# A change to a kernel

A Trainium2 kernel in Tile. Each change is traced through the code before it is run; then its result is given, and at the end why.

## The inputs

From the reference program:

~~~python
D_MODEL = 2048
BATCH = 1
SEQ = 128
DEPTH = 1
DEC_BATCH = 1
DEC_SEQ = 256
PAST_LEN = 128
GRID_W = 64
GLA_HEADS = 4
GLA_DK = 128
GLA_DV = 256
GLA_KEY_WIDTH = GLA_HEADS * GLA_DK
GLA_VAL_WIDTH = GLA_HEADS * GLA_DV
GLA_RANK = 16
GLA_TAU = 16.0
FOURIER_GROUPS = 4
FOURIER_GROUP_DIM = 256
FOURIER_WIDTH = FOURIER_GROUPS * FOURIER_GROUP_DIM
IN_COLS = 2 * GLA_KEY_WIDTH + 2 * GLA_VAL_WIDTH + 2 * GLA_RANK + FOURIER_WIDTH
FFN_HIDDEN = ((8 * D_MODEL + 3 * 256 - 1) // (3 * 256)) * 256
N_MOD = 6
EPS = 1e-6
kernel_name = "hybrid_gla_fnet_diffusion_step"
_drawn_inputs = setup_inputs
def setup_inputs(seed: int = 0) -> dict:
    key = jax.random.key(seed)
    ks = jax.random.split(key, 32)
    f32 = jnp.float32
    nrm = lambda i, shape, s: (jax.random.normal(ks[i], shape, f32) * s)
    gain = lambda i, shape: 1.0 + 0.05 * jax.random.normal(ks[i], shape, f32)
    st_shape = (DEC_BATCH, DEPTH, GLA_HEADS, GLA_DK, GLA_DV)
    return {
        'x_prompt': nrm(0, (BATCH, SEQ, D_MODEL), 1.0),
        'x_sample': nrm(1, (DEC_BATCH, DEC_SEQ, D_MODEL), 1.0),
        'state_gla_fwd': nrm(2, st_shape, 1.0),
        'state_gla_bwd': nrm(3, st_shape, 1.0),
        'c': nrm(4, (DEC_BATCH, D_MODEL), 1.0),
        'c_ctx': nrm(5, (D_MODEL,), 1.0),
        'w_ada': nrm(6, (DEPTH, D_MODEL, N_MOD * D_MODEL), D_MODEL ** -0.5),
        'b_ada': nrm(7, (DEPTH, N_MOD * D_MODEL), 0.02),
        'norm_pre_mix': gain(8, (DEPTH, D_MODEL)),
        'norm_post_mix': gain(9, (DEPTH, D_MODEL)),
        'norm_pre_ffn': gain(10, (DEPTH, D_MODEL)),
        'norm_post_ffn': gain(11, (DEPTH, D_MODEL)),
        'w_in': nrm(12, (DEPTH, D_MODEL, IN_COLS), D_MODEL ** -0.5),
        'w_a2_fwd': nrm(13, (DEPTH, GLA_RANK, GLA_KEY_WIDTH), GLA_RANK ** -0.5),
        'b_a_fwd': nrm(14, (DEPTH, GLA_KEY_WIDTH), 0.1),
        'w_a2_bwd': nrm(15, (DEPTH, GLA_RANK, GLA_KEY_WIDTH), GLA_RANK ** -0.5),
        'b_a_bwd': nrm(16, (DEPTH, GLA_KEY_WIDTH), 0.1),
        'gla_out_norm': gain(17, (DEPTH, GLA_HEADS, GLA_DV)),
        'w_br_gla': nrm(18, (DEPTH, GLA_VAL_WIDTH, D_MODEL), GLA_VAL_WIDTH ** -0.5),
        'w_br_four': nrm(19, (DEPTH, FOURIER_WIDTH, D_MODEL), FOURIER_WIDTH ** -0.5),
        'w_gate': nrm(20, (DEPTH, D_MODEL, 2 * D_MODEL), D_MODEL ** -0.5),
        'b_gate': nrm(21, (DEPTH, 2 * D_MODEL), 0.02),
        'w_out': nrm(22, (DEPTH, D_MODEL, D_MODEL), D_MODEL ** -0.5),
        'w_ffn_gate': nrm(23, (DEPTH, D_MODEL, FFN_HIDDEN), D_MODEL ** -0.5),
        'w_ffn_up': nrm(24, (DEPTH, D_MODEL, FFN_HIDDEN), D_MODEL ** -0.5),
        'w_ffn_down': nrm(25, (DEPTH, FFN_HIDDEN, D_MODEL), FFN_HIDDEN ** -0.5),
    }
def setup_inputs(seed=0):
    import zlib
    import numpy as np
    out = dict(_drawn_inputs(seed))
    spreads = {}
    factors = {'state_gla_fwd': 6.813, 'state_gla_bwd': 6.951, 'gla_out_norm': 3.031, 'b_gate': 8.0}
    for name, (base, spread) in spreads.items():
        noise = np.random.default_rng([zlib.crc32(name.encode()), seed]).standard_normal(out[name].shape)
        drawn = base * np.exp(spread * noise) if base else spread * noise
        out[name] = __import__('jax').numpy.asarray(drawn.astype(out[name].dtype))
    for name, factor in factors.items():
        out[name] = (out[name] * factor).astype(out[name].dtype)
    return out
~~~

## The kernel

This version passes the check below. Parts that the changes do not touch are left out, as marked.

~~~python
import math
from contextlib import ExitStack
import numpy as np
import concourse.bass as bass
import concourse.tile as tile
from concourse import mybir
from concourse._compat import with_exitstack
from concourse.masks import make_identity
F32 = mybir.dt.float32
F32R = mybir.dt.float32r
U32 = mybir.dt.uint32
AF = mybir.ActivationFunctionType
ALU = mybir.AluOpType
PSUM = bass.MemoryType.PSUM
DRAM = bass.MemoryType.DRAM
ENG = mybir.EngineType
P = 128
D = 2048
KT = D // P
TC = 128
TL = 256
T = TC + TL
CH = 64
NH = 4
DK = 128
DV = 256
# ... lines 27 to 32 left out
G = 1024
XU = 2
GD = 256
C_TRI = 0
C_MASK = 512
C_SELS = 640
C_SELR = C_SELS + 2
C_COEF = C_SELR + 64
# ... lines 41 to 50 stand in the diff
    i = np.arange(P)[None, :]
    same = (j // CH) == (i // CH)
    c[:, 0:128] = (same & (j <= i)) / TAU
    c[:, 128:256] = (same & (j >= i)) / TAU
    c[:, 256:384] = (j > i) / TAU
    c[:, 384:512] = (j < i) / TAU
    jc, ic = j % CH, np.arange(CH)[None, :]
    c[:, C_MASK : C_MASK + CH] = jc <= ic
    c[:, C_MASK + CH : C_MASK + 2 * CH] = jc >= ic
    r = np.arange(P)
    for k in range(2):
        c[:, C_SELS + k] = (r % 32) == k
        c[:, C_SELR + 32 * k + k] = 1.0
    rest = ((r >= 32) & (r < 64)) | (r == 97)
    c[:, C_COEF] = rest
    c[:, C_COEF + 1] = np.where(rest, -1, 1)
    c[:, C_SEL3 : C_SEL3 + 96] = (r[:, None] % 32) == (np.arange(96) % 32)[None, :]
# ... lines 68 to 86 stand in the diff
    nc = tc.nc
    PE, ACT, DVE, POOL, SP = nc.tensor, nc.scalar, nc.vector, nc.gpsimd, nc.sync
    ctx.enter_context(nc.allow_non_contiguous_dma(reason="small column loads"))
    const = ctx.enter_context(tc.tile_pool(name="const", bufs=1))
    actp = ctx.enter_context(tc.tile_pool(name="actp", bufs=1))
    wp = ctx.enter_context(tc.tile_pool(name="wp", bufs=4))
    dram = ctx.enter_context(tc.tile_pool(name="dram", bufs=1, space=DRAM))
    cond = const.tile([P, KT, 2], F32, name="cond")
    SP.dma_start(cond, a["cond"])
    spad = const.tile([P, KT, 32], F32, name="spad")
    POOL.memset(spad, 0.0)
    eps_t = const.tile([P, 1], F32, name="eps_t")
    ones = const.tile([P, P], F32, name="ones")
    POOL.memset(eps_t, EPS)
    POOL.memset(ones, 1.0)
    ident = const.tile([P, P], F32, name="ident")
    make_identity(nc, ident)
    cols = const.tile([P, 6, KT], F32, name="cols_b")
    norms = const.tile([P, 4, KT], F32, name="norms")
    bgate = const.tile([P, 32], F32, name="bgate")
    gnorm = const.tile([P, 8], F32, name="gnorm")
    mods = const.tile([P, 6, KT, 2], F32, name="mods")
    bsc1 = const.tile([P, 2, KT], F32, name="bsc1")
    msx = const.tile([P, 3], F32, name="msx")
    coef = const.tile([P, 32], F32, name="coef")
    selr = const.tile([P, 64], F32, name="selr")
    tmp1 = const.tile([P, 1], F32, name="tmp1")
    ctx.enter_context(tc.manual_schedule(engines={ENG.PE, ENG.Activation, ENG.DVE, ENG.Pool}))
    segs = ((0, TC, 0), (TC, T, 1))
    def alloc_A():
        return tuple(actp.tile([P, KT, T], F32R, tag=f"A_{n}", name=f"A_{n}") for n in ("hi", "lo"))
    def alloc_r(t, name):
        return tuple(actp.tile([P, 8, T], F32R, tag=f"{t}_{n}", name=f"{name}_{n}") for n in ("hi", "lo"))
    def halves(t):
        tl = [actp.tile([P, 8, T], F32, tag=f"{t}_{n}", name=f"{t}{n}") for n in ("hi", "lo")]
        return lambda k: tl[k // 8][:, k % 8, :], tl
    def two(w, i):
        return [w[i, 0], w[i, 1]]
    srcs = [a["w_v"][k] for k in range(KT)]
    for i in range(XU, 8):
# ... lines 127 to 144 stand in the diff
            srcs += two(a["w_in"], 8 + i)
        elif b == "b":
            folded.add(len(srcs))
            srcs.append(a["w_br_four"][i])
        else:
            srcs.append(a["w_br_gla"][i])
    for i in range(KT):
        srcs += two(a["w_out"], i)
    HEAD = 3
# ... lines 154 to 156 left out
    first = [two(a["w_" + kind], j) for kind, _, j in ffn_order[:HEAD]]
    srcs += [f[g] for g in range(2) for f in first]
    for kind, _, j in ffn_order[HEAD:]:
        srcs += two(a["w_" + kind], j)
    srcs = iter(enumerate(srcs))
    raws, ready = [], []
    def load(raw=None):
        n, src = next(srcs, (0, None))
        if src is not None:
            if raw is None:
# ... lines 167 to 173 stand in the diff
        w = raw.rearrange("p (g i c) -> p i g c", g=4, i=2)
        DVE.tensor_add(ws[:, 0], w[:, 0], w[:, 1])
# ... lines 176 to 196 stand in the diff
    def settle():
        if half_done:
            half_done.pop()()
    def push(at=None, eng=DVE, hold=False):
        load()
        split(at, eng, hold)
    def take():
        return ready.pop(0)
    def grab(hold=False):
        w = take()
        push(hold=hold)
        return w
    def step(side):
        if side is not None:
            next(side, None)
    def gemm(dst, w, x, kts, n=P, n0=0, k0=0, first=True, last=True):
        for k in range(kts):
            for j, (wi, xi) in enumerate(((0, 0), (0, 1), (1, 0))):
                PE.matmul(
                    dst, w[wi][:, k * n + n0 : k * n + n0 + P], x[xi][:, k0 + k, :],
                    start=first and k == 0 and j == 0, stop=last and k == kts - 1 and j == 2,
                )
    def products(w, todo, by_tile=False):
        order = [(x, y) for x in ((0, 1),) for y in todo] if by_tile else [((0,), y) for y in todo] + [((1,), y) for y in todo]
        for ws, (dst, stat, mov, first, last) in order:
            for w_ in ws:
                for m in range(2):
                    for x_ in range(2 - w_):
                        PE.matmul(
                            dst, stat[x_][m], mov(w[w_], m),
                            start=first and w_ == m == x_ == 0, stop=last and w_ == m == 1,
                        )
    def mov_gu(w, m):
        return w.rearrange("p (n k c) -> p n k c", n=FC, k=2)[:, :, m, :]
    def proj(pool, x, dst, side=None):
        p = pool.tile([P, T], F32, tag="mm", name="pmm")
        for g in range(2):
            gemm(p, grab(), x, 8, k0=8 * g, first=g == 0, last=g == 1)
            if g:
                dst(p)
            step(side)
    def paced(gen, rate):
        due = 0.0
        while True:
            due += rate[0]
            while due >= 1.0:
                due -= 1.0
                if next(gen, 1) is not None:
                    return
            yield
    def split_act(hi, lo, src):
        ACT.copy(hi, src)
        DVE.tensor_sub(lo, src, hi.bitcast(F32))
# ... lines 250 to 257 left out
        for _ in range(n):
            PE.matmul(dst, ones, spad.rearrange("p a b -> p (a b)")[:, 0:T], start=True, stop=True)
    def rsqrt(dst, src, scale):
        ACT.activation(dst, src, AF.Sqrt, bias=eps_t[:, 0:1], scale=scale)
        DVE.reciprocal(dst, dst)
    def rows(pool, dst, r, bufs=2):
# ... lines 264 to 266 left out
        PE.matmul(dst, ones, dg, start=True, stop=True)
    hT = alloc_A()
    psm = ctx.enter_context(tc.tile_pool(name="psm", bufs=3, space=PSUM))
    pss = ctx.enter_context(tc.tile_pool(name="pss", bufs=5, space=PSUM))
    with ExitStack() as s:
# ... lines 272 to 283 left out
        def split_w(kb, defer):
            hi, lo = (wp.tile([P, G], F32R, tag=n, name=n, bufs=4) for n in ("whi", "wlo"))
            hi, lo = hi[:, 0 : XU * P], lo[:, 0 : XU * P]
            raw = xraw.pop(kb)
# ... lines 288 to 314 left out
        pv = [psm.tile([P, 512], F32, tag="mm", name="pv") for _ in range(3)]
        pv += [pss.tile([P, 512], F32, tag="side", name="pv") for _ in range(3)]
        pgm = pss.tile([P, 512], F32, tag="side", name="pgm")
        pgv, pmod = pgm[:, 0:256], pgm[:, 256:512]
        px = pss.tile([P, T], F32, tag="side", name="px")
# ... lines 320 to 329 left out
        def vprod(kb, w, parts, ts=range(3)):
# ... lines 331 to 336 left out
            for j, t, g in order:
                x_, w_ = js[j]
# ... lines 339 to 344 left out
        def flush(acc, first, dst=None, bank=px):
# ... lines 346 to 349 left out
        def xprod(u, kb, w, bank=px):
            def mm():
                for j, (x_, w_) in enumerate(passes(w)):
                    PE.matmul(bank, w_[:, u * P : (u + 1) * P], hT[x_][:, kb, :], start=j == 0, stop=j == 2)
            return mm, lambda dst=None: flush(xacc[u], kb == 0, dst, bank)
        def lrprod(kb):
            def mm():
# ... lines 357 to 360 left out
            return mm, lambda dst=None: flush(lracc, kb == 0, dst)
# ... lines 362 to 388 left out
        for kb in range(KT):
# ... lines 390 to 397 left out
            todo = []
# ... lines 399 to 474 left out
        qk = actp.tile([P, 8, T], F32, tag="C_hi", name="qk")
# ... lines 476 to 478 left out
        push()
        vr = [actp.tile([P, 3, 1024], F32R, tag=t, name="vr") for t in ("B_hi", "B_lo")]
        for t in range(3):
            vprod(KT - 1, prev[0], range(3), (t,))
            if t < XU:
                mm, fl = xprod(t, KT - 1, prev[1])
                mm()
                fl(qk[:, t, :])
            for g in range(2):
                cs = slice(512 * g, 512 * g + 512)
                split_act(vr[0][:, t, cs], vr[1][:, t, cs], pv[2 * t + g])
            if t:
                push()
    adap = ctx.enter_context(tc.tile_pool(name="adap", bufs=1))
    def ada_rest(todo):
        for m in todo:
            for half in range(2):
                acc = adap.tile([P, 2, 1024], F32, tag="adacc", name="adacc")
                for k in range(KT):
                    w = adap.tile([P, 1024], F32, tag="adaw", name="adaw", bufs=2)
                    SP.dma_start(w, a["w_ada"][m - 2, half, k])
                    for c in range(2):
                        if k == 0:
                            DVE.tensor_scalar_mul(acc[:, c, :], w, spad[:, k, c : c + 1])
                        else:
                            DVE.scalar_tensor_tensor(
                                acc[:, c, :], w, spad[:, k, c : c + 1], acc[:, c, :], op0=ALU.mult, op1=ALU.add,
                            )
                    yield
                yield
                pr = pss.tile([P, 256], F32, tag="side", name="pr")
# ... lines 510 to 516 left out
                ACT.copy(ev, pr)
                yield
                pt = pss.tile([P, 2, P], F32, tag="side", name="ptm")
                for b in range(2):
                    PE.transpose(pt[:, b, :], ev[:, b * P : (b + 1) * P], ident)
                src = pt.rearrange("p b (j r) -> p j b r", r=32)
                mh = mods[:, m, 8 * half : 8 * half + 8, :]
                for c in range(2):
                    DVE.tensor_copy(mh[:, :, c].rearrange("p (j b) -> p j b", b=2), src[:, :, :, c])
                bc = lambda v: v[:, 8 * half : 8 * half + 8].unsqueeze(2).to_broadcast([P, 8, 2])
                DVE.tensor_add(mh, mh, bc(bsc1[:, 1, :] if m == 4 else cols[:, m, :]))
# ... lines 528 to 533 stand in the diff
        return qk[:, h:8:4, t * P : (t + 1) * P]
    rate = [1.0]
    ada_gen = ada_rest((2, 3, 4))
    ada = paced(ada_gen, rate)
    with ExitStack() as s:
        pg = s.enter_context(tc.tile_pool(name="pg", bufs=1))
        cg = actp.tile([P, 8 * T], F32R, tag="C_lo", name="cg")
        tri, a2, lr = cg[:, 0:512], cg[0:98, 768:1792], cg[0:98, 7 * T : 8 * T]
        part = pg.tile([P, 512], F32R, name="a2part")
        raw3 = [pg.tile([P, 768], F32, tag=t, name="raw3") for t in ("la", "lah", "lal")]
        SP.dma_start(raw3[0][:, 0:640], a["consts"][:, 0:640])
        SP.dma_start(raw3[0][:, 640:736], a["consts"][:, C_SEL3 : C_SEL3 + 96])
        for c in range(2):
            src = a["a2"][:, 512 * c : 512 * c + 512]
            for n in range(3):
                SP.dma_start(raw3[1 + c][32 * n : 32 * n + 32, 0:512], src[0:32])
            SP.dma_start(raw3[1 + c][96:98, 0:512], src[32:33].to_broadcast([2, 512]))
        mask = pg.tile([P, 2, CH], U32, name="mask")
        ss = pg.tile([P, 3, 4], F32, name="ss")
# ... lines 553 to 556 left out
        def gla():
            def split2(tags, src):
                out = [pg.tile([P, src.shape[1], src.shape[2]], F32R, tag=t, name="part") for t in tags]
                split_act(*out, src)
                return out
            def mm3(dst, w, x, first, last):
                for j, (wi, xi) in enumerate(((0, 0), (0, 1), (1, 0))):
                    PE.matmul(dst, w[wi], x[xi], start=first and j == 0, stop=last and j == 2)
            for h in range(NH):
                vh = [[v[:, t, h * DV : (h + 1) * DV] for v in vr] for t in range(3)]
                kr = pss.tile([P, 3, P], F32, tag="side", name="kr")
                for t in range(3):
                    PE.transpose(kr[:, t, :], kT[:, h, t * P : (t + 1) * P], ident)
                krs = pg.tile([P, 3, P], F32, tag="krs", name="krs")
                ACT.copy(krs, kr)
                att = pg.tile([P, 3, P], F32, tag="att", name="att")
                POOL.memset(att, 0.0)
                s0 = []
                for d in range(2):
                    s0.append(pg.tile([P, 1, DV], F32, tag=f"s0{d}", name="s0"))
                    SP.dma_start(s0[d], a["s0"][d, h])
                yield
                qin, kin, kcr, kout, dec = [], [], [], [], []
                z = [pss.tile([P, n, 2, P], F32, tag="side", name="z") for n in (2, 1)]
# ... lines 581 to 586 left out
                la = pg.tile([P, 3, 2, P], F32, tag="la", name="la")
# ... lines 588 to 594 left out
                lah, lal = (pg.tile([P, 3, 2, P], F32R, tag=t, name=t) for t in ("lah", "lal"))
# ... lines 596 to 600 left out
                for d in range(2):
                    bT = pss.tile([P, T], F32, tag="side", name="bT")
# ... lines 603 to 608 left out
                    sx = pss.tile([P, 2, P], F32, tag="side", name="sx")
# ... lines 610 to 623 left out
                    last = 0 if d else CH - 1
# ... lines 625 to 638 left out
                for d in range(2):
                    ats.append(pss.tile([P, 3, CH], F32, tag="side", name="at"))
                    for c in range(6):
                        cs = slice(c * CH, (c + 1) * CH)
                        PE.matmul(ats[d][hf(c), c // 2, :], kin[d][:, cs], qin[d][:, cs], start=True, stop=True)
                cr = pss.tile([P, 3, CH], F32, tag="side", name="cr")
# ... lines 645 to 670 left out
                apt = pg.tile([P, 2, 3, P], F32R, tag="la", name="ap")
# ... lines 672 to 680 left out
                for d in range(2):
                    for n in range(2):
                        t = n * (1 + d)
                        dl = pss.tile([P, DV], F32, tag="side", name="dl")
                        mm3(dl, [k[:, n, :] for k in kp[d]], vh[t], True, True)
                        new = pg.tile([P, 1, DV], F32, tag=f"S{d}{n}", name="S")
                        if n == 0:
                            ACT.copy(new[:, 0, :], dl)
                            SP.dma_start(o["s"][d, h], new)
                        else:
                            DVE.scalar_tensor_tensor(
                                new[:, 0, :], s0[d][:, 0, :], dec[d][1][:, 0:1], dl, op0=ALU.mult, op1=ALU.add,
                            )
                            S[d] = split2((f"Sh{d}", f"Sl{d}"), new)
                    yield
                for t in range(3):
                    po = pss.tile([P, DV], F32, tag="side", name="po")
# ... lines 698 to 702 left out
                    ACT.copy(on(t, h), po.rearrange("p (a b) -> p a b", a=2))
                    junk = pg.tile([P, DV], F32, tag="krs", name="junk")
                    ACT.activation(junk, po, AF.Square, accum_out=ss[:, t, h : h + 1])
                    yield
            rs = pg.tile([P, 3, 4], F32, name="rs")
            ACT.activation(rs, ss, AF.Sqrt, bias=eps_t[:, 0:1], scale=1.0 / DV)
            DVE.reciprocal(rs, rs)
            for t in range(3):
# ... lines 711 to 713 left out
                yield
        def keep(t, i):
            return lambda p: ACT.copy(t[:, i, :], p)
        for i in range(XU, 4):
            proj(psm, hT, keep(qT, i), ada)
        plr = pss.tile([P, T], F32, tag="side", name="plr")
        PE.matmul(plr[0:96, :], raw3[0][:, 640:736], qk[:, 7, :], start=True, stop=True)
        ACT.copy(lr[0:96], plr[0:96, :])
        DVE.tensor_sub(lr[64:96], plr[64:96, :], lr[64:96].bitcast(F32))
        POOL.memset(lr[96:98].bitcast(F32), 1.0)
        DVE.tensor_copy(tri, raw3[0][:, 0:512])
        DVE.tensor_copy(mask, raw3[0][:, C_MASK : C_MASK + 2 * CH].rearrange("p (a b) -> p a b", a=2))
        for c in range(2):
            dst = a2.rearrange("p (h d j) -> p d h j", d=2, j=P)[:, c]
            raw, up = (x.rearrange("p (h j) -> p h j", j=P) for x in (raw3[1 + c][0:98, 0:512], part[0:98]))
            ACT.copy(up, raw)
            DVE.tensor_scalar_mul(dst, up.bitcast(F32), coef[0:98, 1:2])
            DVE.scalar_tensor_tensor(dst, raw, coef[0:98, 0:1], dst.bitcast(F32), op0=ALU.mult, op1=ALU.add)
# ... lines 732 to 823 stand in the diff
                wr = pc.tile([P, n], F32, tag="ws", name="wr")
                POOL.memset(wr, 0.0)
                for g in range(4):
                    src = a["w_br_four"][8 * h : 8 * h + 8, 32 * g : 32 * g + 1, (2 * g + 1) * P : (2 * g + 2) * P]
                    SP.dma_start(
                        wr[g : g + 65 : 32, :].rearrange("p (i c) -> p i c", c=P),
                        src.rearrange("i p c -> p i c").to_broadcast([3, 8, P]),
                    )
                    if g % 2:
                        yield
                w = wn[:, n * h : n * h + n]
                ACT.copy(w, wr)
                DVE.tensor_sub(w[32:64], wr[32:64], w[32:64].bitcast(F32))
                yield
        df = dft()
        def side():
            while True:
                next(df, None)
                next(ada, None)
# ... lines 843 to 879 stand in the diff
            u = next(gorder, None)
            if u is not None:
                b, i = u
                g = pc.tile([P, T], F32, tag="gate", name="gate", bufs=4)
                SP.dma_start(g, gates_d[i + (16 if b == "b" else 0)])
                y = None
                if b == "a":
                    y = pc.tile([P, T], F32, tag="yb", name="yb", bufs=4)
                    SP.dma_start(y, four_d[i])
                gates[u] = g, y
                raw_gates.append(g)
            if raw_gates and (u is None or len(raw_gates) > 1):
                g = raw_gates.pop(0)
                ACT.activation(g, g, AF.Sigmoid)
        def gcol(p, i):
            pt = pss.tile([P, T], F32, tag="side", name="pt")
            for t in range(3):
                PE.transpose(pt[:, t * P : (t + 1) * P], on(t, i // 2)[:, i % 2, :], ident)
            g = pc.tile([P, T], F32, tag="gs", name="gs")
            ACT.activation(g, p, AF.Silu)
            DVE.scalar_tensor_tensor(g, g, gnorm[:, i : i + 1], pt, op0=ALU.mult, op1=ALU.mult)
            split_act(oT[0][:, i, :], oT[1][:, i, :], g)
        def four(i):
            w = grab(hold=True)
            d = pc.tile([P, 2, HT], F32, tag="fd", name="fd")
            y = pc.tile([P, T], F32, tag="yb", name="y", bufs=4)
            for m, x in enumerate((eT, dT)):
                pf = (pss if m else psm).tile([P, 512], F32, tag="side" if m else "mm", name="pf")
                for k in range(4):
                    c = slice(512 * m + k * P, 512 * m + (k + 1) * P)
                    PE.matmul(pf[:, 0 : 2 * HT], w[0][:, c], x[k], start=k == 0, stop=False)
                    PE.matmul(pf[:, 0:HT], w[1][:, c], x[k][:, 0:HT], start=False, stop=m == 1 and k == 3)
                if m == 0:
                    PE.matmul(pf[:, 0:HT], wn[0:96, i * P : (i + 1) * P], pnr[0:96], start=False, stop=True)
                ACT.copy(d[:, m], pf[:, HT : 2 * HT])
                DVE.tensor_add(d[:, m], d[:, m], pf[:, 0:HT])
            g, _ = gates.pop(("b", i))
            for lo, n, base in ((0, TC, 0), (TC, TL, HC)):
                h = n // 2
                DVE.tensor_add(y[:, lo : lo + h], d[:, 0, base : base + h], d[:, 1, base : base + h])
                DVE.tensor_sub(
                    y[:, lo + h : lo + n], d[:, 0, base + h : base : -1], d[:, 1, base + h : base : -1],
                )
# ... lines 923 to 929 stand in the diff
                if i == 1:
                    gate_of()
                proj(psm, hT, lambda p: gcol(p, i), sd)
                if i == 1:
# ... lines 934 to 939 stand in the diff
                    mT = alloc_A()
                p = psm.tile([P, T], F32, tag="mm", name="pmm")
                gemm(p, grab(hold=True), oT, 8)
                g, y = gates.pop((b, i))
                DVE.tensor_mul(g, g, p)
                DVE.tensor_add(y, y, g)
                settle()
                if late:
                    split_act(*late.pop())
                late.append((mT[0][:, i, :], mT[1][:, i, :], y))
                step(sd)
            gate_of()
        split_act(*late.pop())
    mg32, _ = halves("B")
    x1, x1t = halves("C")
    with ExitStack() as s:
        pe = s.enter_context(tc.tile_pool(name="pe", bufs=2))
        hid_of = lambda: tuple(
            pe.tile([P, FC, T], F32R, tag=f"hid_{n}", name=f"hid_{n}", bufs=1) for n in ("hi", "lo")
        )
        ep = [pe.tile([P, 512], F32, name=f"ep{n}", bufs=1) for n in range(6)]
        pd_stack = s.enter_context(ExitStack())
        pd = pd_stack.enter_context(tc.tile_pool(name="pd", bufs=2))
        for q in range(4):
            SP.dma_start(
# ... lines 965 to 967 left out
        qs = [pd.tile([P, T], F32, tag=f"qs{n}", name="qs", bufs=1) for n in range(3)]
        def add_sq(total, src, first):
            sq = total if first else pd.tile([P, T], F32, tag="sq", name="sq")
            ACT.activation(sq, src, AF.Square)
            return None if first else sq
        def wout(p, i):
            sq0 = add_sq(qs[0], p, i == 0)
            for lo, hi, c in segs:
                ACT.mul(mg32(i)[:, lo:hi], p[:, lo:hi], mods[:, 2, i, c : c + 1])
# ... lines 977 to 985 left out
        def wout_last(p, i):
            sq0, sq2 = (pd.tile([P, T], F32, tag="sq", name="sq") for _ in range(2))
            pr = pd.tile([P, T], F32, tag="pr", name="pr")
            ACT.activation(sq0, p, AF.Square)
            for lo, hi, c in segs:
                ACT.mul(mg32(i)[:, lo:hi], p[:, lo:hi], mods[:, 2, i, c : c + 1])
            ACT.activation(sq2, mg32(i), AF.Square)
            return sq0, pr, sq2
        rate[0] = 0.82
# ... lines 995 to 998 left out
            p = psm.tile([P, T], F32, tag="mm", name="pmm")
# ... lines 1000 to 1028 left out
        E0, S0, S12 = (pss.tile([P, 2, 3, 64], F32, tag="side", name="pst") for _ in range(3))
# ... lines 1030 to 1037 left out
        prow, prow2 = (pss.tile([P, T], F32, tag="side", name="prow") for _ in range(2))
# ... lines 1039 to 1043 left out
        hp = [psm.tile([P, T], F32, tag="mm", name="pmm") for _ in range(HEAD - 1)]
# ... lines 1045 to 1069 left out
        hp.insert(0, pss.tile([P, T], F32, tag="side", name="pmm"))
# ... lines 1071 to 1080 left out
        zt = [pss.tile([P, T], F32, tag="side", name="z") for _ in range(2)]
        zx = psm.tile([P, T], F32, tag="mm", name="zx")
# ... lines 1083 to 1141 left out
        slots = [t[:, n, :] for t, k in (
            (actp.tile([P, 3, G], F32, tag="C_hi", name="u012"), 3), (actp.tile([P, 3, G], F32, tag="C_lo", name="u345"), 3),
            (adap.tile([P, 2, G], F32, tag="adacc", name="u67"), 2),
        ) for n in range(k)]
# ... lines 1146 to 1156 left out
        def left_sums():
            raw = [psums[n // 3][:, 2 * (n % 3) : 2 * (n % 3) + 2, :].rearrange("p a (b c) -> p (a b) c", c=P) for n in range(4)]
# ... lines 1159 to 1161 left out
            add, sub = DVE.tensor_add, DVE.tensor_sub
            def parts(dst, src):
# ... lines 1164 to 1191 left out
        pairs = []
        for _, src in srcs:
# ... lines 1194 to 1208 left out
                e[3] = wp.tile([P, G], F32, tag="raw", name="raw", bufs=2)
# ... lines 1210 to 1232 left out
        def split_next():
# ... lines 1234 to 1236 left out
            kind, c, i, raw = entries.pop(0)
            x, y = (slots[slot(n, c, i)] if kind not in "RD" else None for n in range(2))
            src = raw if kind in "RCGD" else y if kind == "F" else x
            hi, lo = (wp.tile([P, G], F32R, tag=t, name=t, bufs=4) for t in ("whi", "wlo"))
# ... lines 1241 to 1269 left out
            acc, wt = (adap.tile([P, 2, 512], F32, tag="adaw", name=n, bufs=2) for n in ("acc5", "w5"))
# ... lines 1271 to 1284 left out
                pr = psm.tile([P, P], F32, tag="mm", name="pr")
# ... lines 1286 to 1296 left out
                pt = psm.tile([P, P], F32, tag="mm", name="ptm")
# ... lines 1298 to 1315 left out
            p = psm.tile([P, T], F32, tag="mm", name="pmm")
# ... lines 1317 to 1328 left out
                bank[c, n] = pss.tile([P, 512], F32, tag="side", name="pgu")
# ... lines 1330 to 1339 left out
        def evict(c, kind):
            B = {n: bank[c, n] for n in ("p1", "q1", "p5", "q3", "p3", "p6", "p7", "p2", "q2", "p4")}
            add, mul = DVE.tensor_add, DVE.tensor_mul
# ... lines 1343 to 1360 left out
        def turn_hid(dst, t, pool, tag):
# ... lines 1362 to 1365 left out
            hi, lo = (x[:, :, t * P : (t + 1) * P] for x in dst)
# ... lines 1367 to 1379 left out
        rate[0] = 0.85
        ada = paced(ada_last(), rate)
        pd_tiles, hid_last, x1b, done = None, None, None, 0
        for kind, c, i in steps[:-4]:
# ... lines 1384 to 1391 left out
            if kind == "D":
# ... lines 1393 to 1401 left out
                todo = [
# ... lines 1403 to 1442 left out
        ws = []
# ... lines 1444 to 1451 left out
        def last_products(t, j):
            for kh in range(2):
                if t == 0:
                    ws.append(grab2())
                stat = [[x[:, 2 * kh + m, t * P : (t + 1) * P] for m in range(2)] for x in hid_last]
# ... lines 1457 to 1474 left out
        py = {}
# ... lines 1476 to 1478 left out
            py[t, q] = pool.tile([P, 4, P], F32, tag="side" if pool is pss else "mm", name="py")
# ... lines 1480 to 1494 left out
        def store(k0, k1, t0, t1, eng=SP):
            cs = slice(t0 * P, t1 * P)
# ... lines 1497 to 1619 left out
~~~

## The check

Each version is built for the chip and then run in the instruction-level simulator with its race detector on. The run must end, and the outputs must be finite and agree with the reference within bounds. A version can fail by a data race, a semaphore race, a deadlock, NaN or inf, wrong values, a read of memory that it has not written, or a refusal by the build. The simulator fills memory that was never written with NaN and refuses most reads of bytes that still belong to an earlier tile. Tile gives a tile its slot at its first write; tiles of one tag take their slots in the order in which the code first writes them, while other ready work may be reordered; a deadlock over slots is found when the kernel is built.

## Change 1, to the kernel above

~~~diff
--- before.py
+++ after.py
@@ -41,10 +41,11 @@
 C_SEL3 = C_COEF + 2
 HC, HL = TC // 2 + 1, TL // 2 + 1
 HT = HC + HL
-C_CR = C_SEL3 + 96
-C_CT = C_CR + 129 + 129 + 128
-C_LT = C_CT + 2 * HC
-NC = C_LT + 2 * 2 * HL
+C_CE = C_SEL3 + 96
+C_CS = C_CE + 4 * 129
+C_OD = C_CS + 2 * P
+C_CT = C_OD + 4 * 129
+NC = C_CT + 2 * (HT + HL)
 def _constants():
     c = np.zeros((P, NC), np.float32)
     j = np.arange(P)[:, None]
@@ -68,19 +69,26 @@
     jj = np.arange(129)[None, :]
     ce = np.cos(2 * np.pi * ((j * jj) % GD) / GD)
     ce[0] = jj[0] % 2 == 0
-    cs = np.sin(2 * np.pi * ((j * jj[:, :128]) % GD) / GD)
-    ce[:, 128] -= ce[:, 0]
-    c[:, C_CR : C_CR + 129] = ce
-    c[0, C_CR + 129 : C_CR + 258] = jj[0] % 2
-    c[:, C_CR + 258 : C_CR + 386] = cs
-    for base, n in ((C_CT, TC), (C_LT, TL)):
-        h = n // 2 + 1
-        ang = 2 * np.pi * (np.outer(np.arange(n), np.arange(h)) % n) / n
-        sc = 1.0 / math.sqrt(n * GD)
-        kk = n // P
-        w = kk * h
-        for k, m in enumerate((np.cos(ang) * sc, np.sin(ang) * sc)):
-            c[:, base + k * w : base + (k + 1) * w] = m.reshape(kk, P, h).transpose(1, 0, 2).reshape(P, w)
+    cs = np.sin(2 * np.pi * ((j * jj[:, :P]) % GD) / GD)
+    ce[:, P] -= ce[:, 0]
+    for g in range(4):
+        at = C_CE + 129 * g
+        c[:, at : at + P] = np.roll(ce[:, :P], 32 * g, axis=1)
+        c[:, at + P] = ce[:, P]
+        for q in range(4):
+            c[32 * q + g, C_OD + 129 * g : C_OD + 129 * g + P] = jj[0, :P] % 2
+    for n in range(2):
+        c[:, C_CS + P * n : C_CS + P * n + P] = cs
+    places = [[(0, n) for n in range(HC)] + [(1, n) for n in range(HL)]]
+    places.append([(0, n) for n in range(1, HC - 1)] + [(1, n) for n in range(1, HL - 1)])
+    for m, wave in enumerate((np.cos, np.sin)):
+        for r_, (seg, n) in enumerate(places[m]):
+            N, first = ((TC, 0), (TL, HC))[seg]
+            v = wave(2 * np.pi * ((n * np.arange(N // 2 + 1)) % N) / N) / math.sqrt(N * GD)
+            if m == 0 and n == N // 2:
+                v = v / 2
+            at = C_CT + m * (HT + HL) + (first if r_ < P else HT)
+            c[r_ % P, at : at + N // 2 + 1] = v
     return c
 @with_exitstack
 def tile_step(ctx: ExitStack, tc: tile.TileContext, a, o):
@@ -127,18 +135,21 @@
         srcs += two(a["w_in"], i)
     for i in range(32):
         srcs += two(a["w_gate"], i)
-    for h in range(2):
-        for n in range(8):
+    across = set()
+    for n in range(8):
+        for h in range(2):
             src = a["w_in"][16 + 4 * h : 20 + 4 * h, n // 4, :, 256 * (n % 4) : 256 * (n % 4) + 256]
+            across.add(len(srcs))
             srcs.append(src.rearrange("n p x -> p n x"))
     fourier = iter(range(KT))
-    mix_order = [("o", 0)]
-    for i in range(1, 8):
-        mix_order += [("o", i)] + [("b", next(fourier)) for _ in range(1 + (i in (1, 3, 5)))]
+    mix_order = [("o", 0), ("o", 1), ("o", 2)]
+    for i in range(3, 8):
+        mix_order += [("o", i)] + [("b", next(fourier)) for _ in range(1 + (i > 4))]
     for i in range(KT):
         mix_order.append(("a", i))
-        if i in range(1, 13, 2):
+        if i in range(1, 13) and i % 3:
             mix_order.append(("b", next(fourier)))
+    assert next(fourier, None) is None
     folded = set()
     for b, i in mix_order:
         if b == "o":
@@ -167,7 +178,7 @@
                 raw = wp.tile([P, G], F32, tag="raw", name="raw", bufs=2)
             dst = raw if len(src.shape) == 2 else raw.rearrange("p (n x) -> p n x", n=src.shape[1])
             SP.dma_start(dst, src)
-            raws.append((raw, n in folded))
+            raws.append((raw, 1 if n in folded else 2 if n in across else 0))
     fold_in = []
     def fold(raw):
         ws = fold_in[0].tile([P, 2, 4, P], F32, tag="ws", name="ws")
@@ -176,21 +187,40 @@
         DVE.tensor_sub(ws[:, 1], w[:, 1], w[:, 0])
         return ws.rearrange("p i g c -> p (i g c)")
     half_done = []
+    low_due = []
+    crossed = iter(range(KT))
+    wq = const.tile([P, KT, 4], F32, name="wq")
+    def fold_across(raw):
+        x, y = raw.rearrange("p (g i x) -> i p g x", g=2, i=2)
+        DVE.tensor_sub(y, x, y)
+        DVE.scalar_tensor_tensor(x, x, 2.0, y, op0=ALU.mult, op1=ALU.subtract)
+        n, h = divmod(next(crossed), 2)
+        ACT.copy(
+            wq[:, 2 * n : 2 * n + 2, 2 * h : 2 * h + 2],
+            raw.rearrange("p (g i k c) -> p i c k g", g=2, i=2, k=2)[:, 1, 0],
+        )
     def split(at=None, eng=DVE, hold=False, defer=None):
         if raws:
             raw, pairs = raws.pop(0)
+            if pairs == 2:
+                fold_across(raw)
+            while low_due:
+                low_due.pop()()
             hi, lo = (
                 p.tile([P, G], F32R, tag=t, name=n, bufs=b)
                 for n, (p, t, b) in zip(("whi", "wlo"), at or ((wp, "whi", 4), (wp, "wlo", 4)))
             )
-            if pairs:
+            if pairs == 1:
                 raw = fold(raw)
             def rest():
                 ACT.copy(hi, raw)
                 sub = lambda: eng.tensor_sub(lo, raw, hi.bitcast(F32))
                 sub() if defer is None else defer.append(sub)
                 ready.append((hi, lo))
-            if pairs and hold:
+            if pairs == 2:
+                ACT.copy(hi, raw)
+                low_due.append(lambda: (DVE.tensor_sub(lo, raw, hi.bitcast(F32)), ready.append((hi, lo))))
+            elif pairs and hold:
                 half_done.append(rest)
             else:
                 rest()
@@ -528,6 +558,16 @@
                 w1 = {2: 1, 4: 2, 5: 3}.get(m)
                 if w1 is not None:
                     DVE.tensor_mul(mh, mh, bc(norms[:, w1, :]))
+    def over_ends(k, t, r):
+        DVE.tensor_add(t, *(x[:, k : k + 2, :].bitcast(F32) for x in hT))
+        ACT.copy(r[:, :, 0 : HC + 1 : HC], t[:, :, 0 : TC + 1 : TC])
+        for lo, n, e in ((0, TC, 0), (TC, TL, HC)):
+            h, o = n // 2, HT + (0 if lo == 0 else HC - 2)
+            hi = lo + n - 1
+            DVE.tensor_add(r[:, :, e + 1 : e + 1 + h], t[:, :, lo + 1 : lo + 1 + h], t[:, :, hi : hi - h : -1])
+            DVE.tensor_sub(r[:, :, o : o + h - 1], t[:, :, lo + 1 : lo + h], t[:, :, hi : hi - h + 1 : -1])
+    def over_parts(k, r, x):
+        split_act(*(y[:, k % 8 : k % 8 + 2, :] for y in x), r)
     gates_d = dram.tile([32, P, T], F32, name="gates_d")
     qT, kT = qk[:, 0:4, :], qk[:, 4:8, :]
     def on(t, h):
@@ -732,92 +772,95 @@
         for i in range(4):
             proj(psm, hT, keep(kT, i), ada)
         gl = gla()
+        hF = []
+        def ahead():
+            hF.extend(alloc_r("B", "hF"))
+            for k in range(0, 8, 2):
+                t, r = (pg.tile([P, 2, T], F32, tag=n, name=n) for n in ("la", "lah"))
+                over_ends(k, t, r)
+                over_parts(k, r, hF)
+                yield
+        pre = ahead()
         def side():
+            n = 0
             while True:
-                next(gl, None)
-                next(ada, None)
+                n += 1
+                more = [next(gl, 1) for _ in range(1 + (n in (41, 49)))]
+                if more[-1] is None or next(pre, 1) is not None:
+                    next(ada, None)
                 yield
         sd = side()
-        rate[0] = 1.0
+        rate[0] = 1.1
         for i in range(32):
             def gate(p, i=i):
                 g = pg.tile([P, T], F32, tag="gz", name="gz", bufs=2)
                 ACT.activation(g, p, AF.Identity, bias=bgate[:, i : i + 1])
                 SP.dma_start(gates_d[i], g)
             proj(psm, hT, gate, sd)
-        for _ in gl:
-            pass
+        for g in (gl, pre):
+            for _ in g:
+                pass
     four_d = dram.tile([KT, P, T], F32, name="four_d")
     with ExitStack() as s:
         pc = s.enter_context(tc.tile_pool(name="pc", bufs=1))
         fold_in.append(pc)
-        b0 = C_CT
         pw = 448
         d2 = pc.tile([P, 2 * pw], F32R, name="d2")
-        cd = pc.tile([P, NC - b0], F32, name="cd")
-        SP.dma_start(cd, a["consts"][:, b0:NC])
-        cs2 = pc.tile([P, 2, 2, P], F32, name="cs2")
-        for m, c0 in enumerate((C_CR, C_CR + 258)):
-            for n in range(2):
-                SP.dma_start(cs2[:, m, n, :], a["consts"][:, c0 : c0 + P])
-        odd = pc.tile([P, 4, P], F32, name="odd")
-        POOL.memset(odd, 0.0)
-        for g in range(4):
-            SP.dma_start(odd[96 + g : 97 + g, g, :], a["consts"][0:1, C_CR + 129 : C_CR + 129 + P])
-        oT = alloc_r("B", "o")
+        cd = pc.tile([P, NC - C_CE], F32, name="cd")
+        SP.dma_start(cd, a["consts"][:, C_CE:NC])
+        table = lambda at, n, rows=P: cd[0:rows, at - C_CE : at - C_CE + n]
         cl = actp.tile([P, 6 * pw + HT], F32R, tag="C_lo", name="edT")
         pairs = [x[:, n * pw : n * pw + 2 * HT] for x, k in ((cl, 6), (d2, 2)) for n in range(k)]
         eT, dT = pairs[:4], pairs[4:]
         pnr = cl[:, 6 * pw :]
-        ed = {}
-        nyq = pc.tile([P, 3, P], F32, name="nyq")
+        nyq = pc.tile([P, 2, 96], F32, name="nyq")
         POOL.memset(nyq, 0.0)
-        nyqT = pc.tile([P, HT], F32, name="nyqT")
+        xq = pc.tile([P, HT], F32, name="xq")
+        POOL.memset(xq, 0.0)
         wn = pc.tile([P, D], F32R, name="wn")
-        done = [0]
+        X = []
+        parts = ((0, HT, 0), (HT, T, HT + HL))
         def dft():
-            def left(dst, stat, m):
-                for lat, base, n in ((0, C_CT - b0, HC), (1, C_LT - b0, HL)):
-                    for k in range(1 + lat):
-                        c0 = base + (m * (1 + lat) + k) * n
-                        PE.matmul(
-                            dst[:, HC * lat : HC * lat + n], stat(lat + k), cd[:, c0 : c0 + n],
-                            start=k == 0, stop=k == lat,
-                        )
+            def rows_of(m, n):
+                lo, hi, _ = parts[m]
+                return lo + P * n, min(hi, lo + P * n + P)
+            def turned(h, m):
+                y = pc.tile([P, 2, 2, P], F32, tag="hr" if m else "ht", name="yq")
+                for n in range(2):
+                    lo, hi = rows_of(m, n)
+                    r_ = hi - lo
+                    pp = pss.tile([P, 2, 129], F32, tag="side", name="pp")
+                    for k in range(2):
+                        g = 2 * h + k
+                        if m == 0:
+                            PE.matmul(pp[0:r_, k, :], X[g][:, lo:hi], table(C_CE + 129 * g, 129), start=True, stop=False)
+                            PE.matmul(pp[0:r_, k, :], xq[:, lo:hi], table(C_OD + 129 * g, 129), start=False, stop=True)
+                        else:
+                            off = (P - 32 * g) % P
+                            PE.matmul(pp[0:r_, k, 0:P], X[g][:, lo:hi], table(C_CS + off, P), start=True, stop=True)
+                    ACT.copy(y[0:r_, n], pp[0:r_, :, 0:P])
+                    if m == 0:
+                        dst = nyq[0:r_, n, :].rearrange("p (r x) -> p r x", x=32)[:, :, 2 * h : 2 * h + 2]
+                        DVE.tensor_copy(dst, pp[0:r_, :, P].unsqueeze(1).to_broadcast([r_, 3, 2]))
+                return y
+            def along(m, pe, stat):
+                _, _, at = parts[m]
+                r_ = rows_of(m, 1)[1] - rows_of(m, 1)[0]
+                PE.matmul(pe, stat(0, P), table(C_CT + at, HT), start=True, stop=False)
+                PE.matmul(pe[:, HC:HT], stat(1, r_), table(C_CT + at + HT, HL, r_), start=False, stop=True)
             for h in range(2):
-                while done[0] <= h:
+                for m, dst in enumerate((eT, dT)):
+                    y = turned(h, m)
                     yield
-                yield
-                cols_of = []
-                for gi in range(2):
-                    g = 2 * h + gi
-                    x = pc.tile([P, 2, HT], F32, tag="xa", name="xa", bufs=2)
-                    for m in range(2):
-                        pp = pss.tile([P, HT], F32, tag="side", name="pp")
-                        left(pp, lambda k: ed[h][:, k, m, gi, :], m)
-                        ACT.copy(x[:, m], pp)
-                    if gi == 0:
+                    for k in range(2):
+                        pe = pss.tile([P, HT], F32, tag="side", name="pe")
+                        along(m, pe, lambda n, r_: y[0:r_, n, k, :])
+                        split_act(dst[2 * h + k][:, 0:HT], dst[2 * h + k][:, HT:], pe)
+                    if h == 1 and m == 0:
                         pn = pss.tile([P, HT], F32, tag="side", name="pn")
-                        left(pn, lambda k: nyq[:, k, :], 0)
-                        ACT.copy(nyqT, pn)
-                    else:
-                        turn_channels(*cols_of)
-                    cols_of = [g, x]
-                    yield
-                turn_channels(*cols_of)
-                if h == 1:
-                    ACT.copy(pnr, nyqT)
-                    DVE.tensor_sub(pnr[64:96], nyqT[64:96], pnr[64:96].bitcast(F32))
-                yield
-        def turn_channels(g, x):
-            rot = cs2.rearrange("p m n c -> p m (n c)")
-            off = (P - 32 * g) % P
-            for m, dst in enumerate((eT[g], dT[g])):
-                pe = pss.tile([P, HT], F32, tag="side", name="pe")
-                PE.matmul(pe, rot[:, m, off : off + P], x[:, m], start=True, stop=m == 1)
-                if m == 0:
-                    PE.matmul(pe, odd[:, g, :], nyqT, start=False, stop=True)
-                split_act(dst[:, 0:HT], dst[:, HT:], pe)
+                        along(0, pn[0:96], lambda n, r_: nyq[0:r_, n, :])
+                        ACT.copy(pnr[0:96], pn[0:96])
+                        DVE.tensor_sub(pnr[64:96], pn[64:96], pnr[64:96].bitcast(F32))
         def nyq_weights():
             n = D // 2
             for h in range(2):
@@ -843,37 +886,53 @@
                 yield
         sd = side()
         nw = nyq_weights()
-        rate[0] = 0.9
-        for h in range(2):
-            p = [psm.tile([P, 512], F32, tag="mm", name="pfo") for _ in range(3)]
-            for n in range(8):
+        rate[0] = 0.0
+        xb = [pss.tile([P, T], F32, tag="side", name="pfo") for _ in range(4)]
+        qb = pss.tile([P, HT], F32, tag="side", name="pfq")
+        due = []
+        for n in range(8):
+            for h in range(2):
                 w = take()
-                if n < 7:
-                    push()
-                todo = [
-                    (p[t], [[x[:, 2 * n + m, t * P : (t + 1) * P] for m in range(2)] for x in hT], mov_gu, n == 0, n == 7)
-                    for t in range(3)
-                ]
-                products(w, todo, by_tile=n in (0, 7))
+                push()
+                four_w = [x.rearrange("p (g i k c) -> p i k g c", g=2, i=2, k=2) for x in w]
+                for w_ in range(2):
+                    for k in range(2):
+                        kt = 2 * n + k
+                        first, last = kt == 0 and w_ == 0, kt == KT - 1 and w_ == 1
+                        for x_ in range(2 - w_):
+                            mov = hF[x_][:, kt % 8, :]
+                            for g in range(2):
+                                for i, (lo, hi, _) in enumerate(parts):
+                                    PE.matmul(
+                                        xb[2 * h + g][:, lo:hi], four_w[w_][:, i, k, g, :], mov[:, lo:hi],
+                                        start=first and x_ == 0, stop=last,
+                                    )
+                if h and n % 2:
+                    for x_ in range(2):
+                        for k in range(2 * n - 2, 2 * n + 2):
+                            q = 32 * (k % 4)
+                            PE.matmul(
+                                qb[q : q + 4, :], wq[:, k, :], hF[x_][:, k % 8, 0:HT].bitcast(F32),
+                                start=k < 4 and x_ == 0, stop=k >= KT - 4 and x_ == 1,
+                            )
+                if h == 0:
+                    if len(due) > 1 or (due and n > 3):
+                        due.pop(0)()
+                    if n < 4:
+                        t, r = (pc.tile([P, 2, T], F32, tag=z, name=z) for z in ("ht", "hr"))
+                        over_ends(2 * n + 8, t, r)
+                        due.append(lambda k=2 * n + 8, r=r: over_parts(k, r, hF))
+                elif n % 2:
+                    next(nw, None)
                 if n == 7:
-                    ed[h] = pc.tile([P, 3, 2, 2, P], F32, tag="ed", name="ed")
-                    for t in range(3):
-                        pv2 = p[t].rearrange("p (g i c) -> p i g c", g=2, i=2)
-                        e, d = ed[h][:, t, 0], ed[h][:, t, 1]
-                        ACT.copy(e, pv2[:, 0])
-                        DVE.tensor_sub(d, e, pv2[:, 1])
-                        DVE.tensor_add(e, e, pv2[:, 1])
-                    red = pc.tile([P, 3, 2], F32, tag="red", name="red")
-                    DVE.tensor_reduce(red, ed[h][:, :, 0, :, 1:P:2], axis=mybir.AxisListType.X, op=ALU.add)
-                    for r in range(3):
-                        ACT.mul(nyq[:, :, 32 * r + 2 * h : 32 * r + 2 * h + 2], red, -2.0)
-                    ACT.copy(nyq[:, :, 96 + 2 * h : 98 + 2 * h], ed[h][:, :, 1, :, 0])
-                    done[0] = h + 1
-                    push()
-                if n != 6:
-                    step(sd)
-                if n % 2:
-                    next(nw, None)
+                    for g in range(2 * h, 2 * h + 2):
+                        X.append(pc.tile([P, T], F32, tag="yb", name="X", bufs=4))
+                        ACT.copy(X[g], xb[g])
+        for q in range(0, P, 32):
+            ACT.copy(xq[q : q + 4, :], qb[q : q + 4, :])
+        for _ in nw:
+            pass
+        oT = alloc_r("B", "o")
         gates, raw_gates = {}, []
         gorder = iter([u for u in mix_order if u[0] != "o"])
         def gate_of():
@@ -923,7 +982,7 @@
             DVE.tensor_mul(y, y, g)
             SP.dma_start(four_d[i], y)
             settle()
-        rate[0] = 0.0
+        rate[0] = 0.35
         mT, late = None, []
         for b, i in mix_order:
             if b == "o":
@@ -934,6 +993,8 @@
                     gate_of()
                 continue
             if b == "b":
+                for _ in df:
+                    pass
                 four(i)
             else:
                 if mT is None:
~~~

### Trace

1. The hunks, in order.
 - Constants: with `C_SEL3` = 708, `C_CE` = 804, `C_CS` = 1320, `C_OD` = 1576, `C_CT` = 2092, `NC` = 2738.
 - `_constants`: rotated cosine tables, parity rows, and transform rows packed by `places`.
 - Source order: n outside h, an `across` set, a new `mix_order`.
 - `load` tags raws 0/1/2.
 - New `fold_across`, `wq`, `low_due`, `crossed`.
 - New `over_ends` and `over_parts`.
 - `ahead` fills `hF` (tags B_hi, B_lo) through pg tags "la" and "lah".
 - The `pc` block: `cd`, `nyq`, `xq`, `X` (tag "yb"), and a new `dft` using tags "ht" and "hr".
 - Main Fourier loop: four `xb` banks, one `qb` bank, a `due` list, and tiles of tags "ht" and "hr".
 - `rate` becomes 0.35, and `df` is drained before `four`.

2. Do the tables match the fold? `places[0]` has 65 + 129 = 194 rows. Rows 0..64 fill columns 0..64 and rows 65..127 fill columns 65..193. Rows 128..193 go to partitions 0..65 at offset `HT`, all in segment 1. `along` multiplies the first 128 rows over `HT` columns, then adds 66 rows on `HC:HT`. For sine there are 190 rows, and r_ = 62. The layouts agree.

3. `over_ends` slices. For TC, t[1:65] + t[127:63:-1] gives 64 elements to r[1:65]. The difference gives 63 to r[194:257]. For TL, t[129:257] + t[383:255:-1] gives 128 to r[66:194], and the difference gives 127 to r[257:384]. The end columns are 0 and 65 from t at 0 and 128. All 384 columns are written. The doubled middle sample is met by `v = v / 2`.

4. Can `ahead` disturb the live `gla` tiles? `side` reaches `next(pre, 1)` only when `more[-1]` is not None, which means gl is exhausted. The tail loop drains gl before pre. In `ahead`, `over_parts` follows `over_ends` at once, so each `r` is read before the next "lah" tile is written. `vr` in tags B has had its last reader by then. The one slot per tag is enough here.

5. `fold_across`: y becomes x − y, then x becomes 2x − (x − y) = x + y. Both are elementwise in place on identical patterns. Whether unpacking a rearranged access pattern into two works is decided by unprinted library code.

6. `low_due` and the raw slots (bufs=2): a push loads raw j, folds it, then runs the deferred subtraction of j−1. Only the DMA for j+1 waits on j−1, and no compute before that subtraction needs j+1. There is no cycle. The initial depth of `ready` is in lines left out.

7. PSUM count in the main loop: `xb` takes 4 and `qb` 1, the five of `pss`. `step(sd)` is no longer called there, so no sixth "side" tile is asked for inside the loop. `X` takes the four "yb" slots.

8. `hF` ring, index kt % 8. Slots 0,1 are read at n=0 and by the `qb` products at n=1, h=1, and are rewritten by the pop at n=2. Slots 2,3 are rewritten at n=3 and slots 4,5 at n=4, after the `qb` products of n=3. Slots 6,7 are rewritten at n=5. Reads of kt 8,9 at n=4 and of kt 14,15 at n=7 follow their writes. The ring order is right.

9. Is the staging tile `r` safe under the same delay? The line is `t, r = (pc.tile([P, 2, T], F32, tag=z, name=z) for z in ("ht", "hr"))`. It gives no bufs, and the pool is `tc.tile_pool(name="pc", bufs=1)`, so "hr" has one slot. The trips with h=0:
 - n=0: `due` is empty. r(8) is allocated and written by `over_ends`. Its reader is appended as a lambda binding `r=r`, and not yet issued.
 - n=1: `len(due) > 1` is 1 > 1, false, and `n > 3` is false, so nothing is popped. r(10) is allocated, and `over_ends(10, t, r)` issues `ACT.copy(r[:, :, 0 : HC + 1 : HC], ...)`, its first write.
 - n=2: now `due` has two entries, and the pop issues `over_parts(8, r(8), hF)`, an `ACT.copy(hi, src)` and a `DVE.tensor_sub`.
 r(10) can get the slot only once r(8) is released, which needs the reads issued at n=2.

10. Could the scheduler move the n=2 read ahead of the n=1 write? `tc.manual_schedule(engines={ENG.PE, ENG.Activation, ENG.DVE, ENG.Pool})` keeps these engines in the written order, and the Trainium skill's TensorE page gives ACT as strict FIFO. The r(10) copy stands on ACT ahead of the r(8) read. That read cannot start until the r(10) copy does, and the copy waits for the slot that the read would free. This is a closed cycle, independent of timing. Both `pc` and the tag are fully printed, and no other `tile()` call gives "hr" more slots; `turned` also uses it at the pool default.

11. Is `t` caught too? t(8) is read only inside `over_ends`, so "ht" is free at n=1. Only "hr" closes the cycle.

12. The accumulation in `xb`. At kt=0, w_=0, x_=0 the loop issues i=0 with `start` on columns 0:194, then i=1 with `start` on columns 194:384 of the same bank. The Trainium skill's PSUM page says that a first matmul clears the written bits of the whole 2 KiB bank on its quadrants. So the i=0 bits are clear when x_=1 arrives without `start`, and it overwrites. The hi·hi product of kt=0 is lost from columns 0:194. On a chip that would give wrong values if the kernel ever ran.

13. `qb`: k % 4 picks quadrants 0, 32, 64 and 96, one group in each, with `start` only for k < 4 and x_ = 0. Different quadrants are independent regions, so this holds. The copies to `xq[q : q + 4]` start at 0/32/64/96, and `POOL.memset(xq, 0.0)` covers the other rows.

14. Ranking. The cycle over the single "hr" slot is certain in every schedule, and is met while the kernel is being built. The lost partial sum in `xb` is also certain but needs a run, so it comes second. The forecast is that the build reports a deadlock at the first write of the second "hr" tile.

Verdict before the run: it deadlocks (chance of passing: 2 in 100).

### Result

The version deadlocked.

~~~text
DeadlockException: Deadlock detected!
Tile Chi_7736 (needed by I-7750, InstDMACopy from kernel.py::1025) is waiting for a slot of tag 'C_hi' of pool 'actp' (bufs=1); all of that tag's slots are held by qk_1326.
Tile wr_5692 (needed by I-5693, InstMemset from kernel.py::868) is waiting for a slot of tag 'ws' of pool 'pc' (bufs=1); all of that tag's slots are held by wr_5244.
Tile adaw_6173 (needed by I-6174, InstDMACopy from kernel.py::529) is waiting for a slot of tag 'adaw' (without tag= or offset=, a tile's tag is its name) of pool 'adap' (bufs=2); all of that tag's slots are held by adaw_5872, adaw_6025.
Tile gate_6373 (needed by I-6374, InstDMACopy from kernel.py::943) is waiting for a slot of tag 'gate' (without tag= or offset=, a tile's tag is its name) of pool 'pc' (bufs=4); all of that tag's slots are held by gate_5814, gate_5939, gate_6139, gate_6256.
Tile hr_5196 (needed by I-5198, InstTensorCopy from kernel.py::563) is waiting for a slot of tag 'hr' (without tag= or offset=, a tile's tag is its name) of pool 'pc' (bufs=1); all of that tag's slots are held by hr_5122.
Tile raw_5248 (needed by I-5249, InstDMACopy from kernel.py::180) is waiting for a slot of tag 'raw' (without tag= or offset=, a tile's tag is its name) of pool 'wp' (bufs=2); all of that tag's slots are held by raw_5162, raw_5203.
If the tiles on a line above must be live at the same time, raise bufs= for their tag or give some of them another tag.
  line 1671, in kernel: with _tile.TileContext(nc) as tc:
~~~

## Why change 1 failed

Another version passed the same check. Against the failing version:

~~~diff
--- before.py
+++ after.py
@@ -889,7 +889,6 @@
         rate[0] = 0.0
         xb = [pss.tile([P, T], F32, tag="side", name="pfo") for _ in range(4)]
         qb = pss.tile([P, HT], F32, tag="side", name="pfq")
-        due = []
         for n in range(8):
             for h in range(2):
                 w = take()
@@ -905,7 +904,7 @@
                                 for i, (lo, hi, _) in enumerate(parts):
                                     PE.matmul(
                                         xb[2 * h + g][:, lo:hi], four_w[w_][:, i, k, g, :], mov[:, lo:hi],
-                                        start=first and x_ == 0, stop=last,
+                                        start=first and x_ == i == 0, stop=last and i == 1,
                                     )
                 if h and n % 2:
                     for x_ in range(2):
@@ -915,14 +914,13 @@
                                 qb[q : q + 4, :], wq[:, k, :], hF[x_][:, k % 8, 0:HT].bitcast(F32),
                                 start=k < 4 and x_ == 0, stop=k >= KT - 4 and x_ == 1,
                             )
-                if h == 0:
-                    if len(due) > 1 or (due and n > 3):
-                        due.pop(0)()
-                    if n < 4:
+                if 2 <= n < 6:
+                    if h == 0:
                         t, r = (pc.tile([P, 2, T], F32, tag=z, name=z) for z in ("ht", "hr"))
-                        over_ends(2 * n + 8, t, r)
-                        due.append(lambda k=2 * n + 8, r=r: over_parts(k, r, hF))
-                elif n % 2:
+                        over_ends(2 * n + 4, t, r)
+                    else:
+                        over_parts(2 * n + 4, r, hF)
+                if h and n % 2:
                     next(nw, None)
                 if n == 7:
                     for g in range(2 * h, 2 * h + 2):
~~~

The rule comes from the message: every slot of tag 'hr' of pool 'pc' (bufs=1) is held when hr_5196 needs one. The code shows the cycle.

At n=0, h=0, `over_ends(2 * n + 8, t, r)` writes the first `r`. Its only reader is parked by `due.append(lambda k=2 * n + 8, r=r: over_parts(k, r, hF))`. At n=1, `len(due) > 1` sees one entry and `n > 3` is false, so nothing is popped. `over_ends` for k=10 then writes a second `r`, starting with `ACT.copy(r[:, :, 0 : HC + 1 : HC], ...)`. The first tile's readers come only with the pop at n=2, behind that copy on ACT, because `tc.manual_schedule` keeps ACT in written order. The copy needs the slot which those readers would free. The message places the blocked InstTensorCopy at kernel.py::563, which by the hunk header `@@ -528,6 +558,16 @@` is that `ACT.copy` in `over_ends`. So hr_5196 held off by hr_5122 is this pair. The Chi, wr, adaw, gate and raw lines are likely later work stuck behind it.

The repair drops `due`. Under `2 <= n < 6` it calls `over_ends(2 * n + 4, t, r)` at h=0 and `over_parts(2 * n + 4, r, hF)` at h=1 of the same n. Each `r` is thus read before the next is written, with one slot still. This cures the cycle and does not merely silence the check.

On a chip. The build stops while the instructions are being ordered, so no program exists and nothing reaches a chip.

The trace in hindsight. Steps 9 and 10 decided it: two `r` tiles live in one slot, with the freeing read queued behind the blocked write. The message names the same tag, pool and bufs. Recounted: 194 and 190 transform rows, `NC` = 2738, pops at n=2 to 5, ring slots 0,1 rewritten at n=2. Step 11 is consistent with the message, which lists no 'ht' tile. Step 10 rested partly on reading `tc.manual_schedule` as written order, and the result supports this. Step 12's second fault was not run. The passing version does not have it: `start=first and x_ == i == 0` starts each bank once. The unpacking doubt in step 5 and the left-out start of `ready` in step 6 are settled by the passing version, which keeps both.

To carry over. When a change defers a tile's only reader into a list popped on later trips, count how many tiles of that tag are written before the first pop and compare with its bufs, on engines held to written order.
